# A change to a kernel

A Trainium2 kernel in raw Bass. Each change is traced through the code before it is run; then its result is given, and at the end why.

## The inputs

From the reference program:

~~~python
D_MODEL = 1024
BATCH = 1
SEQ = 512
DEPTH = 2
DEC_BATCH = 8
DEC_SEQ = 4
PAST_LEN = 1024
PAGE_SIZE = 128
D_MIX = D_MODEL
A_WIDTH = D_MIX // 2
A_HD = 64
A_HEADS = A_WIDTH // A_HD
A_KV = 2
A_G = A_HEADS // A_KV
CMP_BLOCK = 64
TOPK = 16
WINDOW = 512
Q_BLOCK = 64
ROPE_THETA = 10000.0
FORCE = float(A_G + 1)
M_WIDTH = D_MIX - A_WIDTH
M_HEADS = 4
M_DV = M_WIDTH // M_HEADS
M_DK = M_DV // 2
M_CHUNK = 64
D_FF = ((8 * D_MODEL) // 3 + 127) // 128 * 128
CONV_W = 3
EPS = 1e-6
IN_SPLITS = (A_HEADS * A_HD, 2 * A_KV * A_HD, 2 * A_KV * A_HD, 2 * A_KV * A_HD, 3 * A_HEADS,
             M_HEADS * M_DK, M_HEADS * M_DK, M_WIDTH, M_WIDTH, 2 * M_HEADS)
IN_WIDTH = sum(IN_SPLITS)
kernel_name = 'nsa_mlstm_convffn_hybrid_step'
F32 = jnp.float32
~~~

The reference program's inputs, by name, type and shape:

~~~text
x_prompt: float32 [1, 512, 1024]
x_sample: float32 [8, 4, 1024]
cache_cmp_kv: float32 [2, 80, 128, 2, 2, 64]
cache_sel_kv: float32 [2, 80, 128, 2, 2, 64]
cache_win_kv: float32 [2, 8, 512, 2, 2, 64]
state_mlstm_C: float32 [2, 8, 4, 64, 128]
state_mlstm_n: float32 [2, 8, 4, 64]
state_mlstm_m: float32 [2, 8, 4]
state_ffn_conv: float32 [2, 8, 2, 2816]
page_table: int32 [8, 8]
c_prompt: float32 [1, 1024]
c_sample: float32 [8, 1024]
norm1_g: float32 [2, 1024]
norm2_g: float32 [2, 1024]
w_mod: float32 [2, 1024, 6144]
b_mod: float32 [2, 6144]
w_in: float32 [2, 1024, 2848]
b_if: float32 [2, 8]
mlstm_norm_g: float32 [2, 512]
w_out: float32 [2, 1024, 1024]
w_up: float32 [2, 1024, 5632]
w_conv: float32 [2, 3, 2816]
b_conv: float32 [2, 2816]
w_down: float32 [2, 2816, 1024]
final_g: float32 [1024]
~~~

## The kernel

This version passes the check below. Parts that the changes do not touch are left out, as marked.

~~~python
import numpy as np
import concourse.bass as bass
from concourse import mybir
from contextlib import ExitStack
D = 1024
SEQ = 512
DEPTH = 2
NB = 8
NT = 4
PAST = 1024
PAGE = 128
N_PHYS = 80
HD = 64
AH = 8
KV = 2
AG = AH // KV
BLK = 64
WINDOW = 512
MH = 4
DK = 64
DV = 128
FF = 2816
EPS = 1e-6
KC = D // 128
TS = NB * NT
TT = SEQ + TS
HALF = TT // 2
PT_ = SEQ // 128
NPG = PAST // PAGE
NEG = -1e30
C_Q, C_KC, C_KS, C_KW, C_G = 0, 512, 768, 1024, 1280
C_MQ, C_MK, C_MV, C_MO, C_IF = 1304, 1560, 1816, 2332, 2844
IN_W = 2852
VA = DV + 1
IN_PARTS = [[(1024, 280), (2840, 8)]] + [[(c, 256)] for c in (1304, 1560, 512, 768, 0, 256, 1816, 2072, 2328, 2584)]
N_SLAB_IN = len(IN_PARTS)
IN_WIDE = [sum(w for _, w in parts) for parts in IN_PARTS]
I_MK, I_MV, I_MO = 2, 7, 9
# ... lines 39 to 74 left out
    tb, tt = np.arange(TS) // NT, np.arange(TS) % NT
# ... lines 76 to 106 left out
def trunk_program(nc, A, O):
# ... lines 108 to 112 left out
    X = mybir.AxisListType.X
# ... lines 114 to 116 left out
    with ctx:
        def sb(name, shape, dt=F):
            return ctx.enter_context(nc.sbuf_tensor(name, shape, dt))
# ... lines 120 to 128 left out
        at, K = 0, {}
# ... lines 130 to 132 left out
        ident, ones = K["ident"], K["ones"]
        def view(name, pattern, **kw):
            return K[name].rearrange(pattern, **kw)
        cos, sin = view("cos", "p (t d) -> p t d", t=5), view("sin", "p (t d) -> p t d", t=5)
        xT = sb("xT", [128, KC, TT])
        xnT = sb_both("xnT", [128, KC, TT])
        NSLAB = 3
        slab = [sb_both(f"slab{i}", [128, 4096]) for i in range(NSLAB)]
        big = sb_both("big", [128, 12288])
        proj = big[:, 0:PT_ * IN_W].rearrange("p (t n) -> p t n", t=PT_)
# ... lines 143 to 152 left out
        gates = sb("gates", [128, PT_, 24])
# ... lines 154 to 159 left out
        ps = [ctx.enter_context(nc.psum_tensor(f"ps{i}", [128, 512], F)) for i in range(8)]
# ... lines 161 to 192 left out
        ifg, lf, Gc = w(5, 8), w(5, MH), w(5, MH)
        ms_, gabs, dg = lf, Gc, sb("last_max_diagonal", [MH, MH])[:, :]
# ... lines 195 to 209 stand in the diff
        Pq = xnT[:, 4:8, 0:SEQ]
        PTc_now = big[:, PT_ * IN_W:PT_ * IN_W + SEQ]
# ... lines 212 to 223 left out
        ROUNDS = [(0, 0, 0), (0, 0, 1), (1, 0, 0), (1, 0, 1), (0, 1, 0), (1, 1, 0)]
        SOFT = [(0, 0), (1, 0), (0, 1), (1, 1)]
# ... lines 226 to 254 left out
        w.at = 2 * TT
# ... lines 256 to 259 left out
        w.at = 6656
        ulrow = w(FF)
        csrow = ulrow
        class Signal:
# ... lines 264 to 266 left out
            def at(self, k, L=0, j=0):
                k = k + self.credit
# ... lines 269 to 275 stand in the diff
        pro_silu, pro_ct = ctx.enter_context(nc.semaphore("c_silu")), ctx.enter_context(nc.semaphore("c_transposed"))
# ... lines 277 to 281 left out
        stored = ctx.enter_context(nc.semaphore("outputs_stored"))
# ... lines 283 to 293 left out
        def slab_loads(stage, i, L, j=0):
            s, m = i % NSLAB, PARTS[stage]
            return L * (16 * dmas[s]) + j * (16 * m) + 16 * (first_dma[stage, s] + m * (i // NSLAB + 1))
        MODS = [(s, 0, c) for s, c in zip((0, 1, 2, 3), range(4))]
        MOD_FIRST = []
        for L in range(DEPTH):
# ... lines 300 to 306 left out
        mod_acc, mod_copy, mod_t, mod_add = (sig("mod_accumulated", len(MODS)), sig("mod_part_copied", len(MODS)),
# ... lines 308 to 319 left out
            def at(self, k, L=0):
                return self.whole.at(k + self.before, L if self.L is None else self.L)
# ... lines 322 to 332 left out
        IN_ACT = [(i, t) for i in range(N_SLAB_IN) for t in range(4) if i >= I_MO or (i < I_MV and t % 2 == 0)]
        IN_DVE = [(i, t) for i in range(N_SLAB_IN) for t in range(5) if (i, t) not in IN_ACT]
        in_acc = sig("in_accumulated", N_IN)
        in_act, in_dve, in_ds = sig("in_copied_act", len(IN_ACT)), sig("in_copied_dve", len(IN_DVE)), sig("in_decode_copied", N_SLAB_IN)
# ... lines 337 to 340 left out
        mo_g = sig("output_gates_scaled", 1)
        h_sq = sig("head_squares", MH)
# ... lines 343 to 349 stand in the diff
        cm_pe, cm_dve, cm_exp = sig("cmp_means_scores_probsT", 3), sig("cmp_means_shift_probs_probsT_copied", 4), sig("cmp_exp", 1)
        cm_mean, cm_s, cm_t = [Part(cm_pe, n) for n in range(3)]
        cm_meanc, cm_sub, cm_p, cm_tc = [Part(cm_dve, n) for n in range(4)]
        a_s, a_min, a_exp, a_rden = (sig("attn_scores", 64), sig("attn_min", 64), sig("attn_exp", 64),
# ... lines 354 to 367 left out
        d_max, d_exp = sig("dec_max", 4), sig("dec_exp", 4)
# ... lines 369 to 374 stand in the diff
        win_kept = ctx.enter_context(nc.semaphore("window_rows_and_states_stored"))
# ... lines 376 to 397 left out
        def bc(ap, axis, n):
            a = ap.unsqueeze(axis)
            shape = list(a.shape)
            shape[axis] = n
            return a.to_broadcast(shape)
# ... lines 403 to 413 left out
        def _(sp):
# ... lines 415 to 432 left out
            for L in range(DEPTH):
# ... lines 434 to 444 left out
                def load_in_slab(i):
                    wd, at = IN_WIDE[i], 0
                    dst = raw_in(i).rearrange("p (k n) -> p k n", k=8)
# ... lines 448 to 491 left out
                def up_copies(c, q):
                    dst = slab[(2, 0)[c]][:, :]
                    dst = dst.rearrange("p (k h n) -> p k h n", k=8, h=2)
                    return [(dst[:, :, h, :], wup[L, :, :, h, q]) for h in range(2)]
                def down_copies(row, n):
                    dst = slab[1][:, 0:2 * n * D].rearrange("p (k n) -> p k n", n=D)
# ... lines 498 to 505 left out
        def _(pe):
            mm, tr = nc.tensor.matmul, nc.tensor.transpose
# ... lines 508 to 551 left out
            def mod_turn(g, bank):
                pe.wait_ge(mod_copy.sem, mod_copy.at(g + 1))
                if g:
                    pe.wait_ge(mod_add.sem, mod_add.at(g))
                tr(bank[:, 128:256], modp[g % 2], ident).then_inc(mod_t.sem, 1)
# ... lines 557 to 566 left out
            for L in range(DEPTH):
# ... lines 568 to 588 left out
                def gate_rows():
# ... lines 590 to 592 left out
                    tr(ps[7][0:MH, 0:TS], RT[0:TS, 4, 0, :], idn(TS)).then_inc(gt_dT.sem, 1)
# ... lines 594 to 600 left out
                def head_pair(n):
# ... lines 602 to 608 left out
                    for t in range(PT_):
                        ins = tr(ps[(5, 7)[n % 2]][:, 128 * t:128 * t + 128], proj[:, t, c:c + 128], ident)
                    ins.then_inc(mt_tr.sem, 1)
                def heads_decode():
# ... lines 613 to 621 stand in the diff
                    else:
# ... lines 623 to 633 left out
                    for t in range(3 if i == 0 else 0, 5):
# ... lines 635 to 649 left out
                        if (i, t) in beside:
# ... lines 651 to 660 stand in the diff
                    hp, q_ = slice(64 * (h % 2), 64 * (h % 2) + 64), h // 2
                    if h:
                        pe.wait_ge(ml_E.sem, ml_E.at(4 * h, L))
                    mm(ps[0][:, :], view("onehot", "p (h n) -> p h n", h=MH)[0:MH, h, :], Grow, start=True, stop=True).then_inc(ml_g.sem, 1)
                    g0 = MOD_FIRST[L] + 2 * h
                    for i in range(PT_):
                        n = 128 * (PT_ - i)
                        if h * 4 + i >= 2:
                            pe.wait_ge(ml_W.sem, ml_W.at(h * 4 + i - 1, L))
# ... lines 670 to 675 stand in the diff
                    if h == 0:
                        pe.wait_ge(ml_kw.sem, ml_kw.at(1, L))
                    pe.wait_ge(ml_W.sem, ml_W.at(4 * h + 4, L))
                    if h:
                        pe.wait_ge(ml_numc.sem, ml_numc.at(h, L))
                        pe.wait_ge(ml_Cc.sem, ml_Cc.at(h, L))
                    wo = [0, 512, 896, 1152]
                    va = C_MV + VA * h
                    for t in range(PT_):
                        o_ = ps[3][:, VA * t:VA * t + VA] if t < 3 else ps[4][:, 0:VA]
                        for i in range(t + 1):
                            mm(o_, W[:, wo[i] + 128 * (t - i):wo[i] + 128 * (t - i) + 128], proj[:, i, va:va + VA],
                               start=i == 0, stop=i == t)
                    for i in range(PT_):
# ... lines 690 to 734 stand in the diff
                        u = 2 * s + k
                        pe.wait_ge(a_w.sem, a_w.at(u + 1, L))
                        if s:
                            copied = (a_tca, a_tcd)[k]
                            pe.wait_ge(copied.sem, copied.at(s, L))
# ... lines 740 to 742 left out
                def values(n):
                    g, br = n // 2, n % 2
                    pe.wait_ge(a_tca.sem, a_tca.at(4 * n + 4, L))
                    pe.wait_ge(a_tcd.sem, a_tcd.at(4 * n + 4, L))
                    if n == 0:
                        pe.wait_ge(cm_sub.sem, cm_sub.at(1, L))
# ... lines 749 to 757 left out
                    if br == 1:
                        if g == 0:
# ... lines 760 to 771 stand in the diff
                            ins = tr(ps[7][0:64, 128 * t:128 * t + 128], cS[:, 64 * t:64 * t + 64], ident)
# ... lines 773 to 776 left out
                    if g < MOD_FIRST[L + 1]:
                        if s in (5, 9, 13, 17):
                            if g == MOD_FIRST[L] + 8:
                                pe.wait_ge(cm_tc.sem, cm_tc.at(1, L))
                            pe.wait_ge(mod_add.sem, mod_add.at(g))
# ... lines 782 to 785 left out
                pe.drain().then_inc(stage_done, 1)
                pe.wait_ge(stage_done, stage_end(8, L))
# ... lines 788 to 827 left out
                def turn_keys(r, b):
                    j, br, half = ROUNDS[r]
# ... lines 830 to 834 left out
                    if e >= 2:
                        copied = (d_kta, d_ktd)[b % 2]
                        pe.wait_ge(copied.sem, copied.at(e // 2, L))
                    if r == 5 and b < 2:
                        copied = (d_pta, d_ptd)[b]
# ... lines 840 to 843 left out
                def score(r):
                    j, br, half = ROUNDS[r]
# ... lines 846 to 855 left out
                def turn_probs(u):
                    j, br = SOFT[u]
# ... lines 858 to 877 left out
                def values_of(u):
                    j, br = SOFT[u]
# ... lines 880 to 1103 left out
        def _(act):
# ... lines 1105 to 1117 left out
            def modulated(m, hi, hi_s, shift, between=None):
# ... lines 1119 to 1124 left out
                A_(fr(hi_s), xnT[:, :, SEQ:TT], ACT.Copy).then_inc(x_hi.sem, 1)
# ... lines 1126 to 1133 left out
            def mod_out(g, bank):
                act.wait_ge(mod_acc.sem, mod_acc.at(g + 1))
                A_(modp[g % 2], bank[:, 0:128], ACT.Copy).then_inc(mod_copy.sem, 1)
            def split_in(i, L):
# ... lines 1138 to 1140 left out
                A_(fr(hiW[i % 2][:, 0:8 * IN_WIDE[i]]), raw_in(i), ACT.Copy).then_inc(i_hi.sem, 1)
# ... lines 1142 to 1144 left out
            for L in range(DEPTH):
# ... lines 1146 to 1151 left out
                def gate_exps():
# ... lines 1153 to 1155 left out
                    A_(RT[0:TS, 4, 3, :], RT[0:TS, 4, 3, :], ACT.Exp)
                def heads(n):
                    act.wait_ge(mt_tr.sem, mt_tr.at(n + 1, L))
                    if n < 4:
# ... lines 1160 to 1165 stand in the diff
                    f_, kw_ = (ACT.Sigmoid, {}) if i >= I_MO else (ACT.Copy, {"scale": DK ** -0.5} if i == I_MK else {})
                    if i == 1:
                        gate_log()
                    for t in range(PT_):
# ... lines 1170 to 1173 left out
                        for d, p_ in in_copies(i, proj[:, t, :], ps[n % 4][:, :]):
                            ins = A_(d, p_, f_, **kw_)
# ... lines 1176 to 1181 stand in the diff
                        ins = A_(d, p_, ACT.Copy, **kw_)
                    ins.then_inc(in_ds.sem, 1)
# ... lines 1184 to 1187 left out
                    if i == 6:
                        act.wait_ge(in_dve.sem, in_dve.at(IN_DVE.index((0, 4)) + 1, L))
# ... lines 1190 to 1192 left out
                act.wait_ge(in_dve.sem, in_dve.at(len(IN_DVE), L))
                drain()
                A_(proj_s[:, C_MO:C_MO + 512], proj_s[:, C_MO:C_MO + 512], ACT.Sigmoid)
# ... lines 1196 to 1203 stand in the diff
                        ins = A_(hsq, proj[:, t, C_MV + VA * h:C_MV + VA * h + DV], ACT.Square,
                                 accum_out=hvar[:, 4 * h + t:4 * h + t + 1])
                        drain()
                    ins.then_inc(h_sq.sem, 1)
                wo = [0, 512, 896, 1152]
                for h in range(MH):
# ... lines 1210 to 1217 left out
                    if h == 0:
                        act.wait_ge(d_cmt.sem, d_cmt.at(1, L))
                        kt = ps[7][:, 0:128].rearrange("p (l b h n) -> p l b h n", l=4, h=2, n=2)
# ... lines 1221 to 1246 stand in the diff
                        u = 2 * s + k
                        act.wait_ge(a_min.sem, a_min.at(u + 1, L))
# ... lines 1249 to 1252 left out
                def turned(s):
# ... lines 1254 to 1257 left out
                    A_(probs_at(n, 0, t), ps[4][:, 0:128 * t + 128].rearrange("p (i q) -> p i q", q=128),
                       ACT.Copy).then_inc(a_tca.sem, 1)
                def group_out(g):
                    act.wait_ge(a_o.sem, a_o.at(g + 1, L))
# ... lines 1262 to 1267 stand in the diff
                        exp(s + 2)
                    if s % 8 == 1 and s >= 9:
# ... lines 1270 to 1274 left out
                act.drain().then_inc(stage_done, 1)
                act.wait_ge(stage_done, stage_end(8, L))
                for n in range(4):
                    act.wait_ge(mx_t.sem, mx_t.at(n + 1, L))
                    A_(xnT[:, 4 + n, 0:SEQ], ps[n][:, :], ACT.Copy).then_inc(mx_c.sem, 1)
                def keys_out(r, b):
                    act.wait_ge(d_kt.sem, d_kt.at(4 * r + b + 1, L))
                    A_(KT[:, r % 2, b, :], ps[0][:, :], ACT.Copy).then_inc(d_kta.sem, 1)
                def exp(u):
                    act.wait_ge(d_max.sem, d_max.at(u + 1, L))
                    S_ = scores_at(*SOFT[u])
                    A_(S_, S_, ACT.Exp, bias=small[:, 8 + u:9 + u], accum_out=small[:, 12 + u:13 + u]).then_inc(d_exp.sem, 1)
                def probs_out(u):
# ... lines 1288 to 1291 left out
                    A_(PTs[0:TS, 8, :], ps[7][0:TS, 128:256], ACT.Copy).then_inc(d_pta.sem, 1)
                act.wait_ge(ms_E.sem, ms_E.at(1, L))
                A_(Es, Es, ACT.Exp, bias=Rst[:, 0:1]).then_inc(ms_W.sem, 1)
# ... lines 1295 to 1337 left out
                def split_w(q, cd, wait=True):
                    src = slab[(2, 0)[q % 4 // 2]][:, :].rearrange("p (k h n) -> p k h n", k=8, h=2)
# ... lines 1340 to 1403 left out
        def _(dve):
# ... lines 1405 to 1452 left out
            def mod_sum(g, bank):
                _, l_, c = MODS[g]
                dve.wait_ge(mod_t.sem, mod_t.at(g + 1))
                tt(modT[:, 4 * c:4 * c + 4, :], bank[:, 128:256].rearrange("p (q r) -> p q r", q=4)[:, :, 0:9],
                   bc(colsA[:, 48 * l_ + 4 * c:48 * l_ + 4 * c + 4], 2, 9), ALU.add).then_inc(mod_add.sem, 1)
# ... lines 1458 to 1473 left out
            for L in range(DEPTH):
# ... lines 1475 to 1552 left out
                def rotations(i):
                    if i in (3, 4, 5, 7, 8):
                        dve.wait_ge(in_act.sem, in_act.at(IN_ACT.index((min(i, 6), 2)) + 1, L))
# ... lines 1556 to 1560 left out
                    if i == 5:
                        dve.drain().then_inc(roped.sem, 1)
                    if i in (7, 8):
# ... lines 1564 to 1570 stand in the diff
                    if i == 1:
                        gate_log()
                    for t in range(PT_):
                        if (i, t) in IN_DVE:
# ... lines 1575 to 1578 left out
                            ins.then_inc(in_dve.sem, 1)
                        if (i, t) == (1, 3):
                            gate_difference()
                        if (i, t) == (2, 1):
# ... lines 1583 to 1588 stand in the diff
                        ins = stt(d, p_, DK ** -0.5, d, ALU.mult, ALU.add) if i == I_MK else tt(d, d, p_, ALU.add)
                    ins.then_inc(in_dve.sem, 1)
# ... lines 1591 to 1601 stand in the diff
                    for i in range(PT_):
                        ins = tt(E[:, wo[i]:wo[i] + 128], ps[0][:, 128 * i:128 * i + 128], K["causalT"], ALU.add)
# ... lines 1604 to 1606 left out
                    for i in range(PT_):
                        n = 128 * (PT_ - i)
                        dve.wait_ge(ml_qk.sem, ml_qk.at(4 * h + i + 1, L))
# ... lines 1610 to 1615 stand in the diff
                    n3 = ps[3][:, 0:3 * VA].rearrange("p (t d) -> p t d", d=VA)
                    stt(hden[:, 0:3], n3[:, :, DV], -1.0, RT[:, 0:3, 2, h], ALU.mult, ALU.max)
                    stt(hden[:, 3:4], ps[4][:, DV:VA], -1.0, RT[:, 3, 2, h:h + 1], ALU.mult, ALU.max)
                    drain()
                    tt(hden[:, 0:3], hden[:, 0:3], n3[:, :, DV], ALU.max)
                    tt(hden[:, 3:4], hden[:, 3:4], ps[4][:, DV:VA], ALU.max)
                    drain()
                    V.reciprocal(hden, hden)
                    drain()
                    va = C_MV + VA * h
                    tt(proj[:, 0:3, va:va + DV], n3[:, :, 0:DV], bc(hden[:, 0:3], 2, DV), ALU.mult)
# ... lines 1627 to 1683 stand in the diff
                        u = 2 * s + k
                        x = ps[2 * (s % 2) + k][:, 0:nk]
                        dve.wait_ge(a_s.sem, a_s.at(u + 1, L))
                        V.tensor_tensor_reduce(x, x, K["later"][:, SEQ - nk:SEQ], 1.0, 3.0e38, ALU.add, ALU.min,
                                               nmin[:, u:u + 1]).then_inc(a_min.sem, 1)
                def inverse(s):
                    dve.wait_ge(a_exp.sem, a_exp.at(2 * s + 2, L))
                    V.reciprocal(rden[:, 2 * s:2 * s + 2], den[:, 2 * s:2 * s + 2]).then_inc(a_rden.sem, 1)
                def turned(s):
# ... lines 1693 to 1695 left out
                        dve.wait_ge(a_pv.sem, a_pv.at(n - 1, L))
# ... lines 1697 to 1710 stand in the diff
                    g = MOD_FIRST[L] + 8 + (s - 8) // 4
                    if s in (8, 12, 16, 20) and g < MOD_FIRST[L + 1]:
                        mod_sum(g, ps[7])
                dve.drain().then_inc(stage_done, 1)
                dve.wait_ge(stage_done, stage_end(8, L))
# ... lines 1716 to 1722 left out
                for k in range(KV):
                    h_ = slice(64 * k, 64 * k + 64)
# ... lines 1725 to 1740 left out
                red(small[:, 0:2], ps[7][:, 0:32].rearrange("p (j n) -> p j n", j=2), X, ALU.max, negate=True).then_inc(d_csub.sem, 1)
# ... lines 1742 to 1748 left out
                def scores_out(r):
                    j, br, half = ROUNDS[r]
# ... lines 1751 to 1808 left out
                for s_ in range(2):
                    h_ = slice(64 * s_, 64 * s_ + 64)
# ... lines 1811 to 1830 left out
                for s_ in range(2):
                    h_ = slice(64 * s_, 64 * s_ + 64)
# ... lines 1833 to 1908 left out
                def split_w(q, cd):
                    src = slab[(2, 0)[q % 4 // 2]][:, :].rearrange("p (k h n) -> p k h n", k=8, h=2)
# ... lines 1911 to 2005 left out
        def _(pool):
# ... lines 2007 to 2012 left out
            for dst, src in ((rowsA[0:96, :], r8(A["b_mod"])), (rowsA[96:112, :], r8(A["norm1_g"])), (rowsA[112:128, :], r8(A["norm2_g"])),
# ... lines 2014 to 2017 left out
                pool.dma_start(dst, src).then_inc(rows_in, 16)
            def load_gains(L):
                for dst, src in ((rows_bc[:, 0:512], A["mlstm_norm_g"][L, :].partition_broadcast(128)),
                                 (rows_bc[:, 512:520], A["b_if"][L, :].partition_broadcast(128)),
                                 (m0s[:, :], A["state_mlstm_m"][L, :, :].rearrange("b h -> h b"))):
                    pool.dma_start(dst, src, allow_slow_non_contiguous=True).then_inc(bc_in, 16)
            load_gains(0)
            n_st = [0]
            def decode_scaled(m, shift):
# ... lines 2027 to 2030 left out
                G_(d, x_, bc(rd, 1, KC), ALU.mult)
                pool.drain()
# ... lines 2033 to 2039 stand in the diff
                    n_st[0] += 16
                    return pool.dma_start(dst, src).then_inc(stored, 16)
                def all_stored():
                    pool.wait_ge(stored, L * ST_ALL + n_st[0])
# ... lines 2044 to 2048 left out
                pool.wait_ge(roped.sem, roped.at(1, L))
                for o_p, o_s, c in ((p_cmp, s_cmp, C_KC), (p_sel, s_sel, C_KS), (p_win, s_win, C_KW)):
                    put(o_p[L].rearrange("o (t p) a k d -> p (o t) (a k d)", p=128), proj[:, :, c:c + 256])
                    if c == C_KW:
                        for b in range(NB):
# ... lines 2054 to 2061 stand in the diff
                pool.wait_ge(ml_Cc.sem, ml_Cc.at(MH, L))
# ... lines 2063 to 2071 stand in the diff
                    g, br, t = s // 8, s // 4 % 2, s % 4
                    nk = 128 * t + 128
                    pool.wait_ge(a_rden.sem, a_rden.at(s + 1, L))
                    for k in range(KV):
# ... lines 2076 to 2079 left out
                pool.drain().then_inc(stage_done, 1)
                pool.wait_ge(stage_done, stage_end(8, L))
# ... lines 2082 to 2086 left out
                for h in range(MH):
                    pool.dma_start(gst[32 * h:32 * h + 32, :],
                                   A["mlstm_norm_g"][L, DV * h:DV * h + DV].partition_broadcast(32)).then_inc(gst_in, 16)
# ... lines 2090 to 2132 left out
            for n in range(10):
                t, hf = n // 2, n % 2
                pool.wait_ge(final_copy.sem, final_copy.at(n + 1))
                dst = y_p[0, 128 * t:128 * t + 128, 512 * hf:512 * hf + 512] if t < 4 else \
# ... lines 2137 to 2165 left out
~~~

## The check

Each version is built for the chip and then run in the instruction-level simulator with its race detector on. The run must end, and the outputs must be finite and agree with the reference within bounds. A version can fail by a data race, a semaphore race, a deadlock, NaN or inf, wrong values, a read of memory that it has not written, or a refusal by the build. The simulator fills memory that was never written with NaN and refuses most reads of bytes that still belong to an earlier tile.

## Change 1, to the kernel above

~~~diff
--- before.py
+++ after.py
@@ -195,15 +195,17 @@
         w = carve(work)
         kw = w(PT_, MH * DK)
         E, W = w(1280), w(1280)
+        w.at = 8704
         Cp = w(MH, VA)
         hden, hvar, hsq = w(4), w(16), w(128)
         G_s = sb("g_decode", [MH, 3, TS])
         m0s = sb("m0s", [MH, NB])
         mqks = sb("mqks", [128, 4, TS])
         w = carve(work)
-        qT, ksT, kwT = w(AG, SEQ), w(SEQ), w(SEQ)
         PT = w(2, KV, 13 * 128)
-        VmBD, cS = w(512), w(256)
+        assert w.at <= 6656
+        HEADS = [C_KS, C_KW] + [C_Q + 128 * g for g in range(AG)]
+        VmBD, cS = xnT[:, 3, 0:512], big[:, PT_ * IN_W + SEQ:PT_ * IN_W + SEQ + 256]
         w = carve(rstd)
         KmBD, sm = w(16), w(96)
         nmin, den, rden = w(64), w(64), w(64)
@@ -269,7 +271,7 @@
                 assert not isinstance(k, int) or k >= 1, self.name
                 return L * (self.per_iter * self.trips) + j * self.per_iter + k
         sig = Signal
-        FENCES = (5, 6, 8, 12)
+        FENCES = (8, 12)
         stage_done = ctx.enter_context(nc.semaphore("stage_done"))
         def stage_end(n, L):
             return L * (4 * len(FENCES)) + 4 * (FENCES.index(n) + 1)
@@ -343,7 +345,7 @@
         ml_g, ml_qk = sig("neg_g_spread", MH), sig("mlstm_qk", MH * 4)
         ml_diag, ml_E, ml_W = sig("mlstm_diag_masked", MH), sig("mlstm_decay_ready", MH * 4), sig("mlstm_w_ready", MH * 4)
         ml_num, ml_numc = sig("mlstm_num", MH), sig("mlstm_num_copied", MH)
-        ml_kw, roped = sig("mlstm_kw_ready", 1), sig("roped", 1)
+        ml_kw, roped = sig("mlstm_kw_ready", 1), sig("keys_and_queries_roped", 2)
         h_var, h_root = sig("head_var", 1), sig("head_sqrt", 1)
         ml_Cc = sig("mlstm_state_copied", MH)
         th_tr, th_act, th_dve = sig("heads_transposed", 6), sig("heads_copied_act", 3), sig("heads_copied_dve", 3)
@@ -369,6 +371,8 @@
         d_pt, d_pta, d_ptd, d_pv = (sig("dec_probs_transposed", 4), sig("dec_probsT_copied_act", 4),
                                     sig("dec_probsT_copied_dve", 2), sig("dec_pv", 4))
         d_cmb, d_out = sig("dec_combined", 2), sig("dec_out", 1)
+        KEYS_STORED = 16 * (1 + NB + 2 + 2 + 1 + NB)
+        ST_ALL = 16 * (3 + 2 + NB + 1 + NB + 2 + 16 + 8 + 2)
         st_in = ctx.enter_context(nc.semaphore("decode_state_loaded"))
         sn_in = ctx.enter_context(nc.semaphore("decode_n_rows_loaded"))
         gst_in = ctx.enter_context(nc.semaphore("decode_norm_gain_loaded"))
@@ -613,9 +617,19 @@
                     for n in range(4):
                         ins = tr(ps[4][:, TS * n:TS * n + TS], proj_s[:, C_MQ + 128 * n:C_MQ + 128 * n + 128], idn(TS))
                     ins.then_inc(mt_tr.sem, 1)
+                def turn_head(m):
+                    pe.wait_ge(roped.sem, roped.at(1 if m < 2 else 2, L))
+                    if m >= 3:
+                        copied = (th_act, th_dve)[(m - 3) % 2]
+                        pe.wait_ge(copied.sem, copied.at((m - 3) // 2 + 1, L))
+                    for t in range(PT_):
+                        ins = tr(ps[(4, 5, 7)[m % 3]][:, 128 * t:128 * t + 128], proj[:, t, HEADS[m]:HEADS[m] + 128], ident)
+                    ins.then_inc(th_tr.sem, 1)
                 beside = {(1, 2): gate_sums, (2, 0): gate_rows, (2, 2): gate_columns, (3, 0): lambda: head_pair(0),
                           (3, 2): lambda: head_pair(1), (4, 0): lambda: head_pair(2), (4, 2): lambda: head_pair(3),
-                          (5, 0): heads_decode}
+                          (5, 0): heads_decode, (9, 0): lambda: turn_head(0), (9, 2): lambda: turn_head(1),
+                          (10, 0): lambda: turn_head(2), (10, 1): lambda: turn_head(3), (10, 2): lambda: turn_head(4),
+                          (10, 3): lambda: turn_head(5)}
                 for i, cw in enumerate(IN_WIDE):
                     if i == 0:
                         pe.wait_ge(i_lo0.sem, i_lo0.at(4, L))
@@ -651,10 +665,36 @@
                             beside[i, t]()
                     if i >= 3:
                         block_means(i - 3)
-                pe.drain().then_inc(stage_done, 1)
+                pe.drain()
                 pe.sem_inc(slab_out[1], 1)
                 pe.sem_inc(slab_out[2], 1)
-                pe.wait_ge(stage_done, stage_end(5, L))
+                pe.wait_ge(in_act.sem, in_act.at(len(IN_ACT), L))
+                pe.wait_ge(in_dve.sem, in_dve.at(len(IN_DVE), L))
+                def cmp_means():
+                    for t in range(PT_):
+                        mm(ps[7][:, 256:264], proj[:, t, C_KC:C_KC + 128], K["ind8"][:, 8 - 2 * t:16 - 2 * t], start=t == 0,
+                           stop=t == PT_ - 1)
+                    for t in range(PT_):
+                        ins = mm(ps[7][0:64, 264:392], K["ind8"][:, 8 - 2 * t:72 - 2 * t], proj[:, t, C_KC + 128:C_KC + 256],
+                                 start=t == 0, stop=t == PT_ - 1)
+                    ins.then_inc(cm_mean.sem, 1)
+                def cmp_scores():
+                    pe.wait_ge(cm_meanc.sem, cm_meanc.at(1, L))
+                    pe.wait_ge(th_act.sem, th_act.at(3, L))
+                    pe.wait_ge(th_dve.sem, th_dve.at(3, L))
+                    for t in range(PT_):
+                        for g in range(AG):
+                            ins = mm(ps[6][:, 128 + 64 * t + 16 * g:144 + 64 * t + 16 * g], proj[:, t, 128 * g:128 * g + 128],
+                                     KmBD[:, :], start=True, stop=True)
+                    ins.then_inc(cm_s.sem, 1)
+                def scores(s):
+                    g, br, t = s // 8, s // 4 % 2, s % 4
+                    nk = 128 * t + 128
+                    c = (C_KS, C_KW)[br]
+                    for k in range(KV):
+                        h_ = slice(64 * k, 64 * k + 64)
+                        mm(ps[2 * (s % 2) + k][:, 0:nk], proj[h_, t, 128 * g:128 * g + 128], proj[h_, 0:t + 1, c:c + 128],
+                           start=True, stop=True).then_inc(a_s.sem, 1)
                 pe.wait_ge(d_cmc.sem, d_cmc.at(1, L))
                 tr(ps[7][:, 0:128], Kmd[:, :], ident).then_inc(d_cmt.sem, 1)
                 for h in range(MH):
@@ -670,6 +710,10 @@
                         ins = mm(ps[1 + i % 2][:, 0:n], mqk[hp, 2 + q_, 128 * i:128 * i + 128], mqk[hp, q_, 128 * i:SEQ],
                                  start=True, stop=True)
                         ins.then_inc(ml_qk.sem, 1)
+                    if h == 0:
+                        cmp_means()
+                    if h == 1:
+                        cmp_scores()
                     if h:
                         mod_turn(g0 - 2, ps[7])
                         mod_part(g0 - 1, ps[6])
@@ -690,45 +734,18 @@
                         ins = mm(ps[5][0:64, 0:VA], kw[:, i, DK * h:DK * h + DK], proj[:, i, va:va + VA],
                                  start=i == 0, stop=i == PT_ - 1)
                     ins.then_inc(ml_num.sem, 1)
+                    if h == MH - 1:
+                        scores(0)
                     if h:
                         mod_turn(g0 - 1, ps[7])
                     else:
                         pe.wait_ge(ml_Cc.sem, ml_Cc.at(1, L))
                     mod_part(g0, ps[6])
+                pe.wait_ge(ml_numc.sem, ml_numc.at(MH, L))
+                scores(1)
                 mod_turn(g0, ps[7])
                 mod_part(g0 + 1, ps[6])
-                mod_turn(g0 + 1, ps[7])
-                pe.drain().then_inc(stage_done, 1)
-                pe.wait_ge(stage_done, stage_end(6, L))
-                for n in range(6):
-                    if n >= 4:
-                        copied = th_act if n % 2 == 0 else th_dve
-                        pe.wait_ge(copied.sem, copied.at((n - 4) // 2 + 1, L))
-                    for t in range(PT_):
-                        c = C_Q + 128 * n if n < 4 else (C_KS, C_KW)[n % 2]
-                        ins = tr(ps[n % 4][:, 128 * t:128 * t + 128], proj[:, t, c:c + 128], ident)
-                    ins.then_inc(th_tr.sem, 1)
-                for t in range(PT_):
-                    mm(ps[4][:, 0:8], proj[:, t, C_KC:C_KC + 128], K["ind8"][:, 8 - 2 * t:16 - 2 * t], start=t == 0, stop=t == PT_ - 1)
-                for t in range(PT_):
-                    ins = mm(ps[5][0:64, 0:128], K["ind8"][:, 8 - 2 * t:72 - 2 * t], proj[:, t, C_KC + 128:C_KC + 256],
-                             start=t == 0, stop=t == PT_ - 1)
-                ins.then_inc(cm_mean.sem, 1)
-                pe.wait_ge(cm_meanc.sem, cm_meanc.at(1, L))
-                pe.wait_ge(th_act.sem, th_act.at(3, L))
-                pe.wait_ge(th_dve.sem, th_dve.at(3, L))
-                for t in range(PT_):
-                    for g in range(AG):
-                        ins = mm(ps[6][:, 64 * t + 16 * g:64 * t + 16 * g + 16], qT[:, g, 128 * t:128 * t + 128],
-                                 KmBD[:, :], start=True, stop=True)
-                ins.then_inc(cm_s.sem, 1)
-                def scores(s):
-                    g, br, t = s // 8, s // 4 % 2, s % 4
-                    nk = 128 * t + 128
-                    for k in range(KV):
-                        h_ = slice(64 * k, 64 * k + 64)
-                        mm(ps[2 * (s % 2) + k][:, 0:nk], qT[h_, g, 128 * t:128 * t + 128], (ksT, kwT)[br][h_, 0:nk],
-                           start=True, stop=True).then_inc(a_s.sem, 1)
+                pe.wait_ge(ml_Cc.sem, ml_Cc.at(MH, L))
                 def turn(s):
                     t = s % 4
                     for k in range(KV):
@@ -760,12 +777,12 @@
                             pe.wait_ge(cm_tc.sem, cm_tc.at(1, L))
                         mm(ps[6][:, :], VmBD[0:64, 128 * g:128 * g + 128], PTc_now[0:64, :], start=False, stop=True,
                            skip_group_check=True).then_inc(a_o.sem, 1)
-                scores(0)
-                scores(1)
                 for s in range(32):
                     turn(s)
                     if s + 2 < 32:
                         scores(s + 2)
+                    if s == 1:
+                        mod_turn(g0 + 1, ps[7])
                     if s == 3:
                         pe.wait_ge(cm_p.sem, cm_p.at(1, L))
                         for t in range(PT_):
@@ -1160,6 +1177,12 @@
                         A_(mqk[:, n, :], ps[(5, 7)[n % 2]][:, :], ACT.Copy).then_inc(mt_cp.sem, 1)
                     else:
                         A_(mqks[:, :, :].rearrange("p n t -> p (n t)"), ps[4][:, 0:128], ACT.Copy).then_inc(mt_cp.sem, 1)
+                def head_turned(m):
+                    act.wait_ge(th_tr.sem, th_tr.at(m + 1, L))
+                    if m == 0:
+                        act.wait_ge(stored, L * ST_ALL + KEYS_STORED)
+                    A_(proj[:, :, HEADS[m]:HEADS[m] + 128], ps[(4, 5, 7)[m % 3]][:, :].rearrange("p (t n) -> p t n", t=PT_), ACT.Copy,
+                       scale=-HD ** -0.5 if m >= 2 else 1.0).then_inc(th_act.sem, 1)
                 for i, cw in enumerate(IN_WIDE):
                     if i + 1 < N_SLAB_IN:
                         split_in(i + 1, L)
@@ -1176,6 +1199,8 @@
                         ins.then_inc(in_act.sem, 1)
                         if i in (3, 4) and t in (0, 2):
                             heads(2 * (i - 3) + t // 2)
+                        if (i, t) in ((9, 1), (10, 1), (10, 3)):
+                            head_turned((0, 2, 4)[((9, 1), (10, 1), (10, 3)).index((i, t))])
                     n = 5 * i + 4
                     act.wait_ge(in_acc.sem, in_acc.at(n + 1, L))
                     for d, p_ in in_copies(i, proj_s[:, :], ps[n % 4][0:TS, :]):
@@ -1196,8 +1221,7 @@
                 act.wait_ge(d_cm.sem, d_cm.at(NB, L))
                 A_(Kmd[:, :], ps[6][:, 0:128], ACT.Copy).then_inc(d_cmc.sem, 1)
                 A_(Vmd[:, :], ps[6][:, 128:256], ACT.Copy)
-                act.drain().then_inc(stage_done, 1)
-                act.wait_ge(stage_done, stage_end(5, L))
+                drain()
                 def squares(h):
                     act.wait_ge(ml_numc.sem, ml_numc.at(h + 1, L))
                     for t in range(PT_):
@@ -1221,26 +1245,17 @@
                         to = KmTd[:, :, :].rearrange("p b (h l n) -> p l b h n", h=2, l=4)
                         for l_ in range(4):
                             A_(to[:, l_, :, :, :], kt[:, l_, :, :, :], ACT.Copy)
+                    if h == 2:
+                        act.wait_ge(cm_sub.sem, cm_sub.at(1, L))
+                        A_(cS, cS, ACT.Exp).then_inc(cm_exp.sem, 1)
                     g0 = MOD_FIRST[L] + 2 * h
                     if h:
                         mod_out(g0 - 1, ps[6])
                     act.wait_ge(ml_num.sem, ml_num.at(h + 1, L))
                     A_(Cp[0:64, h, :], ps[5][0:64, 0:VA], ACT.Copy).then_inc(ml_Cc.sem, 1)
-                    mod_out(g0, ps[6])
                     if h:
                         squares(h - 1)
-                squares(MH - 1)
-                mod_out(g0 + 1, ps[6])
-                act.wait_ge(h_var.sem, h_var.at(1, L))
-                A_(hvar, hvar, ACT.Sqrt).then_inc(h_root.sem, 1)
-                act.drain().then_inc(stage_done, 1)
-                act.wait_ge(stage_done, stage_end(6, L))
-                for n in range(0, 6, 2):
-                    act.wait_ge(th_tr.sem, th_tr.at(n + 1, L))
-                    dst, scale = (qT[:, n, :], -HD ** -0.5) if n < 4 else (ksT[:, :], 1.0)
-                    A_(dst, ps[n % 4][:, :], ACT.Copy, scale=scale).then_inc(th_act.sem, 1)
-                act.wait_ge(cm_sub.sem, cm_sub.at(1, L))
-                A_(cS, cS, ACT.Exp).then_inc(cm_exp.sem, 1)
+                    mod_out(g0, ps[6])
                 def exp(s):
                     nk = 128 * (s % 4) + 128
                     for k in range(KV):
@@ -1262,6 +1277,10 @@
                     A_(xnT[:, g, 0:SEQ], ps[6][:, :], ACT.Copy).then_inc(a_oc.sem, 1)
                 exp(0)
                 exp(1)
+                squares(MH - 1)
+                mod_out(g0 + 1, ps[6])
+                act.wait_ge(h_var.sem, h_var.at(1, L))
+                A_(hvar, hvar, ACT.Sqrt).then_inc(h_root.sem, 1)
                 for s in range(32):
                     turned(s)
                     if s + 2 < 32:
@@ -1564,7 +1583,15 @@
                         for t in (2 * (i - 7), 2 * (i - 7) + 1):
                             rope_prompt(C_Q, 8, t, t + 1)
                     if i == 8:
+                        dve.drain().then_inc(roped.sem, 1)
                         rope_decode(C_Q, 8)
+                def head_turned(m):
+                    dve.wait_ge(th_tr.sem, th_tr.at(m + 1, L))
+                    if m == 1:
+                        dve.wait_ge(stored, L * ST_ALL + KEYS_STORED)
+                    dst, src = proj[:, :, HEADS[m]:HEADS[m] + 128], ps[(4, 5, 7)[m % 3]][:, :].rearrange("p (t n) -> p t n", t=PT_)
+                    ins = ts_(dst, src, -HD ** -0.5, None, ALU.mult) if m >= 2 else cp(dst, src)
+                    ins.then_inc(th_dve.sem, 1)
                 for i, cw in enumerate(IN_WIDE):
                     if i + 1 < N_SLAB_IN:
                         low_in(i + 1)
@@ -1583,6 +1610,10 @@
                             gate_max()
                         if (i, t) == (2, 3):
                             gate_exponents()
+                        if (i, t) in ((9, 3), (10, 2)):
+                            head_turned(1 if i == 9 else 3)
+                    if i == 10:
+                        head_turned(5)
                     n = 5 * i + 4
                     dve.wait_ge(in_ds.sem, in_ds.at(i + 1, L))
                     for d, p_ in in_copies(i, proj_s[:, :], ps[n % 4][TS:2 * TS, :]):
@@ -1591,11 +1622,45 @@
                     if i == 0:
                         gate_inputs()
                     rotations(i)
-                dve.drain().then_inc(stage_done, 1)
-                dve.wait_ge(stage_done, stage_end(5, L))
+                drain()
                 tt(kw[:, :, :].rearrange("p t (h d) -> p t h d", h=MH),
                              proj[:, :, C_MK:C_MK + 256].rearrange("p t (h d) -> p t h d", h=MH),
                              bc(RT[:, 0:4, 1, :], 3, DK), ALU.mult).then_inc(ml_kw.sem, 1)
+                V.memset(KmBD[:, :], 0.0)
+                c4 = cS.rearrange("p (t h n) -> p t h n", t=PT_, h=AH)
+                smv = sm[:, 0:32].rearrange("p (t h) -> p t h", t=PT_)
+                def cmp_means():
+                    dve.wait_ge(cm_mean.sem, cm_mean.at(1, L))
+                    drain()
+                    for k in range(KV):
+                        h_ = slice(64 * k, 64 * k + 64)
+                        cp(KmBD[h_, 8 * k:8 * k + 8], ps[7][h_, 256:264])
+                    vr = bc(ps[7][0:64, 264:392].rearrange("p (k d) -> p k d", k=KV), 1, AG)
+                    tt(VmBD[0:64, :].rearrange("p (g k d) -> p g k d", k=KV, g=AG), vr,
+                       bc(K["hmask"][0:64, :].rearrange("p (g k) -> p g k", k=KV), 3, HD), ALU.mult).then_inc(cm_meanc.sem, 1)
+                def cmp_shift():
+                    dve.wait_ge(cm_s.sem, cm_s.at(1, L))
+                    tt(c4, bc(view("cmpadd", "p (t n) -> p t n", t=PT_), 2, AH),
+                       ps[6][:, 128:384].rearrange("p (t h n) -> p t h n", t=PT_, h=AH), ALU.subtract)
+                    drain()
+                    red(smv, c4, X, ALU.max)
+                    drain()
+                    tt(c4, c4, bc(smv, 3, 8), ALU.subtract).then_inc(cm_sub.sem, 1)
+                def cmp_probs():
+                    dve.wait_ge(cm_exp.sem, cm_exp.at(1, L))
+                    tt(c4, c4, bc(view("cmp01", "p (t n) -> p t n", t=PT_), 2, AH), ALU.mult)
+                    drain()
+                    red(smv, c4, X, ALU.add)
+                    drain()
+                    ts_(sm[:, 32:64], sm[:, 0:32], 0.5, None, ALU.max)
+                    drain()
+                    V.reciprocal(sm[:, 64:96], sm[:, 32:64])
+                    drain()
+                    gv = gates[:, :, :].rearrange("p t (k g b) -> p t g k b", b=3, k=KV)
+                    smg = sm[:, 0:32].rearrange("p (t g k) -> p t g k", t=PT_, g=AG)
+                    tt(smg, sm[:, 64:96].rearrange("p (t g k) -> p t g k", t=PT_, g=AG), gv[:, :, :, :, 0], ALU.mult)
+                    drain()
+                    tt(c4, c4, bc(smv, 3, 8), ALU.mult).then_inc(cm_p.sem, 1)
                 wo = [0, 512, 896, 1152]
                 for h in range(MH):
                     dve.wait_ge(ml_g.sem, ml_g.at(h + 1, L))
@@ -1610,6 +1675,12 @@
                         dve.wait_ge(ml_E.sem, ml_E.at(4 * h + i + 1, L))
                         tt(W[:, wo[i]:wo[i] + n], E[:, wo[i]:wo[i] + n], ps[1 + i % 2][:, 0:n], ALU.mult).then_inc(ml_W.sem, 1)
                     g0 = MOD_FIRST[L] + 2 * h
+                    if h == 0:
+                        cmp_means()
+                    if h == 1:
+                        cmp_shift()
+                    if h == 2:
+                        cmp_probs()
                     if h:
                         mod_sum(g0 - 2, ps[7])
                     dve.wait_ge(ml_num.sem, ml_num.at(h + 1, L))
@@ -1627,57 +1698,11 @@
                     ts_(proj[:, 3, va:va + DV], ps[4][:, 0:DV], hden[:, 3:4], None, ALU.mult).then_inc(ml_numc.sem, 1)
                     if h:
                         mod_sum(g0 - 1, ps[7])
-                Hv = proj[:, :, C_MV:C_MV + MH * VA].rearrange("p t (h d) -> p t h d", d=VA)[:, :, :, 0:DV]
-                Mo = proj[:, :, C_MO:C_MO + 512].rearrange("p t (h d) -> p t h d", h=MH)
-                dve.wait_ge(mo_g.sem, mo_g.at(1, L))
-                dve.wait_ge(h_sq.sem, h_sq.at(MH, L))
-                ts_(hvar, hvar, 1.0 / DV, EPS, ALU.mult, ALU.add).then_inc(h_var.sem, 1)
-                dve.wait_ge(h_root.sem, h_root.at(1, L))
-                V.reciprocal(hvar, hvar)
-                drain()
-                mod_sum(g0, ps[7])
-                tt(Hv, Hv, bc(hvar.rearrange("p (h t) -> p t h", t=PT_), 3, DV), ALU.mult)
-                drain()
-                tt(Mo, Mo, Hv, ALU.mult)
-                mod_sum(g0 + 1, ps[7])
-                dve.drain().then_inc(stage_done, 1)
-                dve.wait_ge(stage_done, stage_end(6, L))
-                V.memset(KmBD[:, :], 0.0)
-                for n in range(1, 6, 2):
-                    dve.wait_ge(th_tr.sem, th_tr.at(n + 1, L))
-                    dst, scale = (qT[:, n, :], -HD ** -0.5) if n < 4 else (kwT[:, :], 1.0)
-                    ts_(dst, ps[n % 4][:, :], scale, None, ALU.mult).then_inc(th_dve.sem, 1)
-                dve.wait_ge(cm_mean.sem, cm_mean.at(1, L))
-                for k in range(KV):
-                    h_ = slice(64 * k, 64 * k + 64)
-                    cp(KmBD[h_, 8 * k:8 * k + 8], ps[4][h_, 0:8])
-                vr = bc(ps[5][0:64, 0:128].rearrange("p (k d) -> p k d", k=KV), 1, AG)
-                tt(VmBD[0:64, :].rearrange("p (g k d) -> p g k d", k=KV, g=AG), vr,
-                                bc(K["hmask"][0:64, :].rearrange("p (g k) -> p g k", k=KV), 3, HD), ALU.mult).then_inc(cm_meanc.sem, 1)
-                dve.wait_ge(cm_s.sem, cm_s.at(1, L))
-                c4 = cS.rearrange("p (t h n) -> p t h n", t=PT_, h=AH)
-                smv = sm[:, 0:32].rearrange("p (t h) -> p t h", t=PT_)
-                tt(c4, bc(view("cmpadd", "p (t n) -> p t n", t=PT_), 2, AH),
-                   ps[6][:, 0:256].rearrange("p (t h n) -> p t h n", t=PT_, h=AH), ALU.subtract)
-                drain()
-                red(smv, c4, X, ALU.max)
-                drain()
-                tt(c4, c4, bc(smv, 3, 8), ALU.subtract).then_inc(cm_sub.sem, 1)
-                def cmp_probs():
-                    dve.wait_ge(cm_exp.sem, cm_exp.at(1, L))
-                    tt(c4, c4, bc(view("cmp01", "p (t n) -> p t n", t=PT_), 2, AH), ALU.mult)
-                    drain()
-                    red(smv, c4, X, ALU.add)
-                    drain()
-                    ts_(sm[:, 32:64], sm[:, 0:32], 0.5, None, ALU.max)
-                    drain()
-                    V.reciprocal(sm[:, 64:96], sm[:, 32:64])
-                    drain()
-                    gv = gates[:, :, :].rearrange("p t (k g b) -> p t g k b", b=3, k=KV)
-                    smg = sm[:, 0:32].rearrange("p (t g k) -> p t g k", t=PT_, g=AG)
-                    tt(smg, sm[:, 64:96].rearrange("p (t g k) -> p t g k", t=PT_, g=AG), gv[:, :, :, :, 0], ALU.mult)
-                    drain()
-                    tt(c4, c4, bc(smv, 3, 8), ALU.mult).then_inc(cm_p.sem, 1)
+                def head_gated(n):
+                    t, h = n // MH, n % MH
+                    va, mo = C_MV + VA * h, C_MO + DV * h
+                    stt(proj[:, t, mo:mo + DV], proj[:, t, va:va + DV], hvar[:, 4 * h + t:4 * h + t + 1], proj[:, t, mo:mo + DV],
+                        ALU.mult, ALU.mult)
                 def lowest(s):
                     nk = 128 * (s % 4) + 128
                     for k in range(KV):
@@ -1697,14 +1722,24 @@
                     cp(probs_at(n, 1, t), ps[5][:, 0:128 * t + 128].rearrange("p (i q) -> p i q", q=128)).then_inc(a_tcd.sem, 1)
                 lowest(0)
                 lowest(1)
+                mod_sum(g0, ps[7])
+                dve.wait_ge(h_sq.sem, h_sq.at(MH, L))
+                ts_(hvar, hvar, 1.0 / DV, EPS, ALU.mult, ALU.add).then_inc(h_var.sem, 1)
                 inverse(0)
-                cmp_probs()
                 for s in range(32):
                     if s + 1 < 32:
                         inverse(s + 1)
                     turned(s)
                     if s + 2 < 32:
                         lowest(s + 2)
+                    if s == 2:
+                        mod_sum(g0 + 1, ps[7])
+                        dve.wait_ge(h_root.sem, h_root.at(1, L))
+                        V.reciprocal(hvar, hvar)
+                        dve.wait_ge(mo_g.sem, mo_g.at(1, L))
+                        drain()
+                    if 9 <= s < 25:
+                        head_gated(s - 9)
                     if s == 3:
                         dve.wait_ge(cm_t.sem, cm_t.at(1, L))
                         cp(PTc_now[0:64, :], ps[7][0:64, :]).then_inc(cm_tc.sem, 1)
@@ -2033,7 +2068,6 @@
                 G_(d4, d4, bc(scale_n[:, :, 1:9], 3, NT), ALU.mult)
                 pool.drain()
                 G_(d4, d4, bc(modT[:, shift:shift + KC, 1:9], 3, NT), ALU.add).then_inc(n_pool.sem, 1)
-            ST_ALL = 16 * (3 + 2 + NB + 1 + NB + 2 + 16 + 8 + 2)
             for L in range(DEPTH):
                 n_st[0] = 0
                 def put(dst, src):
@@ -2054,8 +2088,8 @@
                             put(o_s[L][b, WINDOW - NT:WINDOW].rearrange("t a k d -> t (a k d)"), proj_s[NT * b:NT * b + NT, c:c + 256])
                     else:
                         put(o_s[L].rearrange("b t a k d -> (b t) (a k d)"), proj_s[:, c:c + 256])
-                pool.drain().then_inc(stage_done, 1)
-                pool.wait_ge(stage_done, stage_end(5, L))
+                assert n_st[0] == KEYS_STORED
+                pool.wait_ge(in_act.sem, in_act.at(len(IN_ACT), L))
                 Mo = proj[:, :, C_MO:C_MO + 512]
                 pool.wait_ge(bc_in, 48 * (L + 1))
                 nc.gpsimd.tensor_tensor(Mo, Mo, bc(rows_bc[:, 0:512], 1, PT_), ALU.mult).then_inc(mo_g.sem, 1)
@@ -2063,9 +2097,6 @@
                 put(p_C[L].rearrange("o h k v -> k (o h) v"), Cp[0:64, :, 0:DV])
                 pool.dma_start(p_n[L].rearrange("o h k -> k (o h)"), Cp[0:64, :, DV], allow_slow_non_contiguous=True).then_inc(stored, 16)
                 n_st[0] += 16
-                all_stored()
-                pool.drain().then_inc(stage_done, 1)
-                pool.wait_ge(stage_done, stage_end(6, L))
                 if L + 1 < DEPTH:
                     load_gains(L + 1)
                 for s in range(32):
~~~

### Trace

1. The hunks, in order.
   - Layout: `Cp`, `hden`, `hvar`, `hsq` start at 8704 of `work`. `qT`/`ksT`/`kwT` vanish and turned heads go back into `proj`. `VmBD` moves to `xnT[:, 3, 0:512]`, `cS` to `big`.
   - `FENCES` loses 5 and 6. `roped` counts to 2. `KEYS_STORED` and a hoisted `ST_ALL` appear.
   - PE: `turn_head` into banks 4, 5, 7 during slabs 9 and 10. `cmp_means` goes to `ps[7]` columns 256:392 at h=0, `cmp_scores` to `ps[6]` columns 128:384 at h=1. `scores(0)`, `scores(1)` come early, and `mod_turn(g0 + 1, ps[7])` moves to s=1.
   - ACT: `head_turned` for m=0, 2, 4, the `cS` exp at h=2, `mod_out(g0)` after `squares`, and the last square root after `exp(1)`.
   - DVE: `head_turned` for m=1, 3, 5, compressed-branch pieces inside h=0..2, `mod_sum(g0 + 1)` at s=2, `head_gated` at s=9..24.
   - Pool: fences 5 and 6 and `all_stored()` go; an `in_act` wait replaces them.

2. Space. `Cp` ends at 8704+516=9220, `hden` at 9224, `hvar` at 9240, `hsq` at 9368. The old carve ended at 3072+6656+512+256=10496, so it fits. `PT` is 2·2·13·128=6656, which meets the assert exactly. `cS` ends at 11408+512+256=12176 of 12288. Space closes.

3. Store count. 16·(1+8+2+2+1+8) is 22 stores; the leading part of `ST_ALL`, 3+2+8+1+8, is also 22. The next pool stores wait for `ml_Cc.at(MH, L)`, which comes after both readers. In layer 1, `ST_ALL + KEYS_STORED` is therefore the total issued, so intermediate DMA increments cannot satisfy it early. This closes on `assert n_st[0] == KEYS_STORED` and that wait.

4. Head turning. m=0, 1, 2 use banks 4, 5, 7. m=3 waits `th_act` 1, m=4 `th_dve` 1, m=5 `th_act` 2. ACT copies m=0 at (9,1) and m=2 at (10,1); DVE copies m=1 at (9,3), m=3 at (10,2), m=5 before its slab-10 decode wait. Does (10,3) deadlock? `th_act` 2 comes at ACT (10,1), after the transposes at (10,0), so no cycle. The key columns are overwritten only after `stored`. Query transposes for m≥2 wait `roped` 2, which DVE gives at i=8. This closes.

5. `PT` over `kw`, `E`, `W`. `PT` is written after `turn(s)`, which PE issues after every numerator matmul. The Trainium skill's TensorE page has matmuls completing in program order, and `ml_W.at(4 * h + 4, L)` was waited. This closes. `VmBD` in `xnT[:, 3]` is overwritten by `group_out(3)` only after `a_o`, incremented by the last matmul that reads `VmBD`. This closes too.

6. Early scores. `scores(0)` writes banks 0 and 1 after `ml_W` 16. `scores(1)` writes banks 2 and 3 after `ml_numc.at(MH, L)`. `turn(0)` uses banks 4 and 5, freed by `ml_numc` and by `pe.wait_ge(ml_Cc.sem, ml_Cc.at(MH, L))`. Closed.

7. Bank 7 at h=0. PE writes `Kmd` to `ps[7][:, 0:128]` and increments `d_cmt`; ACT reads it through `kt` in four copies. Is `cmp_means`, writing `ps[7][:, 256:264]` and `264:392`, ordered behind those reads? Its last printed preceding wait is `ml_W.at(2, L)` at i=3. That needs early `ml_E` increments, which says nothing about `kt` copies standing later in ACT's h=0 body. The wait that covers ACT's h=0 body, `ml_Cc.at(1, L)`, stands after `cmp_means`. ACT lines 1210 to 1217 are left out, so whether the decay exps come wholly before `kt` is not printed; no printed line orders the copies before PE. The Trainium skill's PSUM page makes a TensorE write with a ScalarE read in one bank × quadrant a collision even at disjoint columns.

8. Bank 6 at h=1. `cmp_scores` increments `cm_s`. DVE reads `ps[6][:, 128:384]` in `cmp_shift`. PE goes on with `mod_turn(g0 - 2, ps[7])`, then `mod_part(g0 - 1, ps[6])`, which uses columns 0:128. For h=1, `mod_turn(M)` waits `mod_copy` M+1 and, if M, `mod_add` M. Both precede DVE's `mod_sum(M)`, which stands after `cmp_shift`. The body of `mod_part` is left out, so a wait could hide there. The attention loop gives its own `pe.wait_ge(mod_add.sem, mod_add.at(g))` before using a single bank, which suggests there is none. This is a second probable bank conflict.

9. Bank 7 at the move of `mod_turn(g0 + 1, ps[7])`. PE at s=1 transposes into `bank[:, 128:256]`, all 128 partitions. DVE reads it at s=2: `inverse(3)`, `turned(2)`, `lowest(4)`, then `mod_sum(g0 + 1, ps[7])`. At s=3 PE does `turn(3)`, `scores(5)`, then `pe.wait_ge(cm_p.sem, cm_p.at(1, L))` and `tr(ps[7][0:64, 128 * t:128 * t + 128], ...)`. For t=1 that writes columns 128:256 of partitions 0..63, the very bytes `mod_sum` reads.

10. Does any wait put that write after the read? `cm_p` is given by `cmp_probs()` at h=2, long before. `turn(3)` waits `a_tcd.at(3)`, given by `turned(2)`, which precedes `mod_sum(g0 + 1)` on DVE. It also waits `a_w` 7 and 8; Pool reaches those from `a_rden.at(4)`, given by `inverse(3)`, again earlier. The `scores(5)` body has no wait. `mod_add` for this turn is not waited before the transposes. The read and the overwrite are unordered, on identical bytes. In the earlier version fence 6 separated them, and it is gone.

11. Pool. `tensor_tensor(Mo, Mo, bc(rows_bc[:, 0:512], ...))` reads `rows_bc`. `load_gains(L + 1)` then writes it by DMA after only `ml_Cc`, with the drain and fence removed. `ml_Cc` from ACT does not depend on `mo_g`, so this write-after-read rests on Pool queue order alone. It is a further possible race in layer 0.

12. DVE remainder. `head_gated` first runs at s=9, after `h_root`, the reciprocal, the `mo_g` wait and a drain at s=2; the 16 calls cover s=9..24. ACT increments `h_root` before its `turned(0)`, so no cycle forms. This closes.

13. Weighing. Counts, space and waits for progress close. Steps 9 and 10 show an unordered overlap whose waits are all printed. Steps 7 and 8 point to earlier bank conflicts in the mLSTM loop, with some lines unseen, and step 11 adds a weaker one. Timing may let the values survive, but an ordering check should object. The forecast is a data race, first around bank 7 or bank 6.

Verdict before the run: it fails with a data race (chance of passing: 10 in 100).

### Result

The version failed with a data race.

~~~text
PsumBankConflict: PSUM bank conflict (core 0): PE WRITE(ps7) and the earlier Activation READ(ps7) both use PSUM bank 7, partitions 0-31, and nothing orders them: the earlier instruction is Activation instruction #100 and engine PE is only synchronized with Activation instructions through #93.
Prior Instruction I-14670 : ACT Activation out=[dt.float32@decode_k_means_set+6:[[128, 128], [8, 16], [1, 2]]] in=[dt.float32@ps7_set+96:[[512, 128], [1, 32]], 0, 1, 0] func=ActivationFunctionType.Copy 
Current Instruction I-5889 :  PE Matmult out=[dt.float32@ps7_set+256:[[512, 128], [1, 8]]] in=[dt.float32@shape_constants_set+1288:[[3261, 128], [1, 8]], dt.float32@big_set+512:[[12288, 128], [1, 128]]] start_tensor_calc=True stop_tensor_calc=False tile_size=(128, 128) tile_position=(0, 0) 
~~~

## Trying a fix

Step 7 found this fault: the `ps7` read, Activation #100, is the last `kt` copy, PE's write at column 256 is `cmp_means`, and PE has synchronized only through #93. `ml_Cc` 1 supplies the order. Steps 8, 10 and 11 show the same slip.

~~~diff
--- before.py
+++ after.py
@@ -711,8 +711,7 @@
                                  start=True, stop=True)
                         ins.then_inc(ml_qk.sem, 1)
-                    if h == 0:
-                        cmp_means()
                     if h == 1:
                         cmp_scores()
+                        pe.wait_ge(cm_sub.sem, cm_sub.at(1, L))
                     if h:
                         mod_turn(g0 - 2, ps[7])
@@ -741,4 +740,5 @@
                     else:
                         pe.wait_ge(ml_Cc.sem, ml_Cc.at(1, L))
+                        cmp_means()
                     mod_part(g0, ps[6])
                 pe.wait_ge(ml_numc.sem, ml_numc.at(MH, L))
@@ -786,4 +786,5 @@
                     if s == 3:
                         pe.wait_ge(cm_p.sem, cm_p.at(1, L))
+                        pe.wait_ge(mod_add.sem, mod_add.at(g0 + 2))
                         for t in range(PT_):
                             ins = tr(ps[7][0:64, 128 * t:128 * t + 128], cS[:, 64 * t:64 * t + 64], ident)
@@ -2098,4 +2099,5 @@
                 pool.dma_start(p_n[L].rearrange("o h k -> k (o h)"), Cp[0:64, :, DV], allow_slow_non_contiguous=True).then_inc(stored, 16)
                 n_st[0] += 16
+                pool.wait_ge(mo_g.sem, mo_g.at(1, L))
                 if L + 1 < DEPTH:
                     load_gains(L + 1)
@@ -2109,4 +2111,5 @@
                         nc.gpsimd.tensor_scalar(Pq[:, u % 4, 0:nk], Pq[:, u % 4, 0:nk], rden[:, u:u + 1], gates[:, t, c:c + 1],
                                                 ALU.mult, ALU.mult).then_inc(a_w.sem, 1)
+                all_stored()
                 pool.drain().then_inc(stage_done, 1)
                 pool.wait_ge(stage_done, stage_end(8, L))
~~~

ACT gives `ml_Cc` 1 after the `kt` copies, and needs only `ml_num` 1, so the moved `cmp_means` forms no cycle. `cm_sub` frees bank 6, `mod_add` frees bank 7, `mo_g` covers `rows_bc`, and the store wait covers `Cp`. Counts and space stay unchanged. The main risk is a further overlap, in left-out lines, that fences 5 and 6 used to order; it keeps the chance only a little above even. Chance of passing: 60 in 100.

The patched version passed the check.

The pass confirms that the reported pair is ordered, so the patch cures it; it was not run on a chip. "needs only `ml_num` 1" is false: ACT also waits for `d_cmt`, which PE gives before the head loop, so no cycle follows from it. "the same slip" says too much: step 11 concerns SBUF bytes that a DMA writes, not a PSUM bank. DVE's copies of the means can no longer run beside the h=0 numerator matmuls, and PE now waits for `cm_sub` at h=1. No run tested the other waits alone. Step 8's wait rests on `mod_part`'s unseen body, and `all_stored()` on a guess that left-out lines reuse `Cp`'s bytes.

## Why change 1 failed

The deciding rule, from the Trainium skill's PSUM page, is that a TensorE write and a ScalarE read of one bank × quadrant must be ordered even at disjoint columns. Before the change fence 6 stood between the head loop and the means, which used banks 4 and 5. The page says hardware does not arbitrate: an overlap raises an error and colliding reads mostly get wrong data. A chip is therefore exposed whenever they overlap (not run).

The trace in hindsight. The forecast was right. Step 7 found the reported pair; it stayed cautious because ACT lines are left out, and the message settles that the copies were not ordered. Step 13's "whose waits are all printed" says too much, since lines 740 to 742, inside `turn`, are left out. Recounted: 22 stores; `cS` ends at 12176; `ml_W` 2; `a_w` 7 and 8; `a_rden` 4. Step 13 leaned more on steps 9 and 10 than on step 7, which the run met. The patched version adds a wait for each of steps 8, 10 and 11, but no run reported those three pairs, so its pass does not show that each of them was a fault.

To carry over. When a fence is removed and work moves into a loop that already uses its PSUM bank, find for each new access the wait that orders it after every earlier access by another engine to the same bank and quadrant, disjoint columns included.
